# Two-layer transformer block with attention, pooling, dense feed-forward and mixture of experts

A Trainium2 kernel in raw Bass, and a series of changes to it. Each change is traced through the code, then its result is given.

The kernel runs two layers on 256 tokens: norms, attention and a dense feed-forward, then a mixture of 8 experts whose weights pass through a ring of 6 `raw` slots. Each engine has its own instruction stream, and semaphores such as `multiplied`, `sq_done` and `hid_ready_m` order them. In an expert round the scalar and vector engines split each of the 42 weight units into `whi` and `wlo`, and the tensor engine multiplies them into PSUM banks. For each of the 7 blocks of a round the scalar engine applies `Silu` to a gate bank and writes one half of `sg`; the vector engine multiplies that half with the up bank into `hid` and increments `hid_ready_m`. The tensor engine then transposes `hid` and applies the down projection; in block 0 it scatters the previous round's result, which the vector engine adds back to `x`.

## The inputs

The reference program's inputs, by name, type and shape:

~~~text
x: float32 [1, 256, 1024]
ev_norm_mix: float32 [1, 1024]
ev_w_in: float32 [1, 1024, 928]
ev_pool_w: float32 [1, 4, 128, 128]
ev_pool_scale: float32 [1, 4, 128]
ev_q_norm: float32 [1, 256]
ev_w_q_up: float32 [1, 256, 768]
ev_kv_norm: float32 [1, 128]
ev_w_kv_up: float32 [1, 128, 1024]
ev_w_out: float32 [1, 1024, 1024]
ev_norm_ffn: float32 [1, 1024]
ev_ffn_w_gate: float32 [1, 1024, 2816]
ev_ffn_w_up: float32 [1, 1024, 2816]
ev_ffn_w_down: float32 [1, 2816, 1024]
od_norm_mix: float32 [1, 1024]
od_w_in: float32 [1, 1024, 2560]
od_rel_bias: float32 [1, 8, 257]
od_sgu_norm_g: float32 [1, 4, 128]
od_sgu_norm_b: float32 [1, 4, 128]
od_sgu_w: float32 [1, 4, 128, 128]
od_sgu_b: float32 [1, 4, 128]
od_w_out: float32 [1, 1024, 1024]
od_norm_ffn: float32 [1, 1024]
od_router: float32 [1, 1024, 8]
od_moe_w_gate: float32 [1, 8, 1024, 3584]
od_moe_w_up: float32 [1, 8, 1024, 3584]
od_moe_w_down: float32 [1, 8, 3584, 1024]
final_norm: float32 [1024]
~~~

## The kernel

This version passes the check below. Parts that the changes do not touch are left out, as marked.

~~~python
from contextlib import ExitStack
import numpy as np
import concourse.bass as bass
from concourse import mybir
F32 = mybir.dt.float32
F32R = mybir.dt.float32r
I32 = mybir.dt.int32
ALU = mybir.AluOpType
ACT = mybir.ActivationFunctionType
AX = mybir.AxisListType.X
P = 128
D = 1024
KD = D // P
SEQ = 256
TC = SEQ // P
HEADS = 8
EPS = 1e-6
NEG = -1e30
POOL_G, POOL_W = 4, (2, 4, 8, 16)
PAD = 16
A_W = 512
QR, KVR, ROPE = 256, 128, 32
LAT = QR + KVR + ROPE
NOPE, VD, DQ = 64, 64, 96
HR = ROPE // 2
FF = 2816
HD = 64
REL = 128
NE = 8
EFF = 3584
UNIT = 2048
RAW = 6
SPLIT = 3
FFS = FF // 256
U_EVEN = 2 + 1 + 1 + 2 + 4
U_FFN = 3 * FFS
U_ODD = 10 + 4
U_DENSE = U_EVEN + U_FFN + U_ODD
JB = EFF // 512
U_EXP = 6 * JB
MORE = 3
ROUNDS = NE + MORE
assert U_EXP % RAW == 0 and U_EXP % SPLIT == 0
CONSTS = {}
_at = 0
for _n, _w in (("ident", P), ("tri", P), ("ones", P), ("causal", P), ("iota", P), ("mask0", P), ("mask1", 2 * P),
               ("cos", TC * HR), ("sin", TC * HR), ("invcnt", POOL_G * PAD), ("low", NE * NE), ("eidx", NE), ("eps", 1)):
    CONSTS[_n] = (_at, _at + _w)
    _at += _w
N_CONST = _at
PARAMS = {}
_at = 0
for _n, _w in (("g_mix0", KD), ("g_ffn0", KD), ("g_mix1", KD), ("g_ffn1", KD), ("pool_scale", POOL_G), ("q_norm", 2),
               ("kv_norm", 1), ("router", KD * NE), ("pool_w", POOL_G * P), ("sgu_w", POOL_G * P)):
    PARAMS[_n] = (_at, _at + _w)
    _at += _w
N_PARAM = _at
ROWS = {}
_at = 0
for _n, _w in (("sgu_b", 512), ("sgu_g", 512), ("sgu_nb", 512), ("g_ffn1", D), ("g_final", D)):
    ROWS[_n] = (_at, _at + _w)
    _at += _w
N_ROW = _at
U_ODD0 = U_EVEN + U_FFN
PT_TILES = [(0, h, 0) for h in range(HEADS)] + [(1, h, kc) for h in range(HEADS) for kc in range(2)]
PT_BANK = (6, 7, 0, 1, 2, 3)
def FFN_GATE(step):
    return U_EVEN + (0 if step == 0 else 3 * step - 1)
def UP_END(j):
    return 3 if j == 0 else 6 * j + 1
def HT_AT(j):
    return min(6 * j + 7, U_EXP - 1)
def constants():
    c = np.zeros((P, N_CONST), np.float32)
    def put(name, value):
        a, b = CONSTS[name]
        c[:, a:b] = np.asarray(value, np.float32).reshape(P, b - a) if np.ndim(value) else value
    p, r = np.arange(P)[:, None], np.arange(P)[None, :]
    put("ident", p == r)
    put("tri", p < r)
    put("ones", 1.0)
    put("causal", p <= r)
    put("iota", np.broadcast_to(r, (P, P)))
    keys = np.arange(2 * P)[None, :]
    put("mask0", np.where(r // 64 <= p // 64, 0.0, NEG))
    put("mask1", np.where(keys // 64 <= (P + p) // 64, 0.0, NEG))
    inv = (np.float32(1.0) / np.power(np.float32(10000.0), np.arange(0, ROPE, 2, dtype=np.float32) / np.float32(ROPE))).astype(np.float32)
    ang = (np.arange(SEQ, dtype=np.float32)[:, None] * inv[None, :]).astype(np.float32).astype(np.float64)
    put("cos", np.cos(ang).reshape(TC, P, HR).transpose(1, 0, 2).reshape(P, -1))
    put("sin", np.sin(ang).reshape(TC, P, HR).transpose(1, 0, 2).reshape(P, -1))
    t = np.arange(PAD)
    put("invcnt", np.broadcast_to(np.stack([1.0 / np.minimum(t + 1, w) for w in POOL_W]).reshape(1, -1), (P, POOL_G * PAD)))
    e = np.arange(NE)
    put("low", np.broadcast_to((e[None, :] < e[:, None]).reshape(1, -1), (P, NE * NE)))
    put("eidx", np.broadcast_to(e[None, :], (P, NE)))
    put("eps", EPS)
    return c
def build(nc, t):
    ctx = ExitStack()
    with ctx:
        def sb(stack, name, shape, dt=F32):
            return stack.enter_context(nc.sbuf_tensor(name, shape, dt))
        def sem(name):
            return ctx.enter_context(nc.semaphore(name))
        raw = sb(ctx, "raw", [P, RAW, UNIT])
        cst = sb(ctx, "cst", [P, N_CONST])
        prm = sb(ctx, "prm", [P, N_PARAM])
        rows = sb(ctx, "rows", [P, N_ROW])
        x = sb(ctx, "x", [P, TC, D])
        xn = sb(ctx, "xn", [P, TC, D])
        hT = sb(ctx, "hT", [P, KD, SEQ])
        ms = sb(ctx, "ms", [P, 5, TC])
        mse = sb(ctx, "mse", [P, 5, TC])
        std = sb(ctx, "std", [P, 5, TC])
        rstd = sb(ctx, "rstd", [P, 5, TC])
        lg = sb(ctx, "lg", [P, TC, NE])
        gt = sb(ctx, "gt", [P, TC * NE, NE])
        eq = sb(ctx, "eq", [P, TC * NE, NE])
        rank = sb(ctx, "rank", [P, TC, NE])
        chosen = sb(ctx, "chosen", [P, TC, NE])
        first = sb(ctx, "first", [P, TC, NE])
        second = sb(ctx, "second", [P, TC, NE])
        v1 = sb(ctx, "v1", [P, TC])
        v2 = sb(ctx, "v2", [P, TC])
        dv = sb(ctx, "dv", [P, TC])
        ev = sb(ctx, "ev", [P, TC])
        w1 = sb(ctx, "w1", [P, TC])
        w2 = sb(ctx, "w2", [P, TC])
        gates = sb(ctx, "gates", [P, TC, NE])
        tmp8 = sb(ctx, "tmp8", [P, TC, NE])
        pos = sb(ctx, "pos", [P, TC, NE])
        cnt = sb(ctx, "cnt", [P, NE])
        over = sb(ctx, "over", [P, NE])
        kx = sb(ctx, "kx", [P, NE])
        pairs = sb(ctx, "pairs", [P, NE, NE])
        mj = sb(ctx, "mj", [P, MORE, NE])
        info_f = sb(ctx, "info_f", [P, 1 + MORE])
        info = sb(ctx, "info", [P, 1 + MORE], I32)
        slot_of = sb(ctx, "slot_of", [P, ROUNDS + 1, TC])
        gate_of = sb(ctx, "gate_of", [P, ROUNDS + 1, TC])
        dense = ExitStack()
        mixT = sb(dense, "mixT", [P, KD, SEQ])
        bias0 = sb(dense, "bias0", [P, HEADS, P])
        bias1 = sb(dense, "bias1", [P, HEADS, SEQ])
        qT = sb(dense, "qT", [P, HEADS, SEQ])
        kT = sb(dense, "kT", [P, HEADS, SEQ])
        S0 = sb(dense, "S0", [P, HEADS, P])
        S1 = sb(dense, "S1", [P, HEADS, SEQ])
        PT = sb(dense, "PT", [P, 3 * HEADS, P])
        vv = sb(dense, "vv", [P, TC, HEADS * VD])
        att = sb(dense, "att", [P, TC, HEADS * VD])
        mx = sb(dense, "mx", [P, TC, HEADS])
        nmx = sb(dense, "nmx", [P, TC, HEADS])
        sums = sb(dense, "sums", [P, TC, HEADS])
        rec = sb(dense, "rec", [P, TC, HEADS])
        even = ExitStack()
        lat = sb(even, "lat", [P, TC, LAT])
        lms = sb(even, "lms", [P, 2, TC])
        lmse = sb(even, "lmse", [P, 2, TC])
        lstd = sb(even, "lstd", [P, 2, TC])
        lrstd = sb(even, "lrstd", [P, 2, TC])
        latn = sb(even, "latn", [P, TC, QR + KVR])
        kr96 = sb(even, "kr96", [P, TC, DQ])
        ropek = sb(even, "ropek", [P, 4, TC, HR])
        latT = sb(even, "latT", [P, 3, SEQ])
        qq = sb(even, "qq", [P, TC, HEADS, DQ])
        ropeq = sb(even, "ropeq", [P, 4, TC * HEADS, HR])
        apad = sb(even, "apad", [P, POOL_G, PAD + SEQ])
        win1 = sb(even, "win1", [P, POOL_G, PAD + SEQ])
        win2 = sb(even, "win2", [P, POOL_G, PAD + SEQ])
        pooled = sb(even, "pooled", [P, POOL_G, SEQ])
        early = sb(even, "early", [P, POOL_G, PAD])
        even.close()
        odd = ExitStack()
        silu0 = sb(odd, "silu0", [P, 2, 2 * SEQ])
        hid0 = sb(odd, "hid0", [P, 2, 2 * SEQ])
        gv = sb(odd, "gv", [P, TC * POOL_G, P])
        gmean = sb(odd, "gmean", [P, TC * POOL_G])
        gsq = sb(odd, "gsq", [P, TC * POOL_G, P])
# ... lines 180 to 202 left out
        B = [ctx.enter_context(nc.psum_tensor(f"bank{i}", [P, 512], F32)) for i in range(8)]
        def C(name):
            a, b = CONSTS[name]
            return cst[:, a:b]
        def PR(name):
            a, b = PARAMS[name]
            return prm[:, a:b]
        def RW(name):
            a, b = ROWS[name]
            return rows[:, a:b]
# ... lines 213 to 216 left out
        x_ready = sem("x_ready")
        sq_done, mse_ready, std_ready = sem("sq_done"), sem("mse_ready"), sem("std_ready")
        xn_ready, xT_done = sem("xn_ready"), sem("xT_done")
        hT_act, hT_dve = sem("hT_act"), sem("hT_dve")
# ... lines 221 to 239 left out
        placeT_done, place_ready = sem("placeT_done"), sem("place_ready")
        g_done, u_done, sg_ready_m, hid_ready_m = sem("g_done"), sem("u_done"), sem("moe_silu_ready"), sem("moe_hid_ready")
        hT_done_m, ht_hi_ready, ht_ready = sem("moe_hidT_done"), sem("ht_hi_ready"), sem("ht_ready")
        y_done, y_hi_ready, y_ready, y_zeroed = sem("y_done"), sem("y_hi_ready"), sem("y_ready"), sem("y_zeroed")
# ... lines 244 to 246 left out
        def rows_of(w, r0, nk, c0, c1):
            return w[r0:r0 + nk * P, c0:c1].rearrange("(k p) n -> p k n", p=P)
# ... lines 249 to 274 left out
        def expert_unit(kind, e, j, half):
            w = t["od_moe_w_" + kind]
            if kind == "down":
                r0 = j * 512 + half * 256
                return w[bass.ds(e, 1), r0:r0 + 256, :].rearrange("e (k p) n -> p (e k) n", p=P)
            return w[bass.ds(e, 1), half * 512:half * 512 + 512, j * 512:j * 512 + 512].rearrange("e (k p) n -> p (e k) n", p=P)
        order = []
        for j in range(JB):
            order += [("gate", j, 0), ("gate", j, 1), ("up", j, 0), ("up", j, 1)]
            if j:
                order += [("down", j - 1, 0), ("down", j - 1, 1)]
        order += [("down", JB - 1, 0), ("down", JB - 1, 1)]
        assert len(order) == U_EXP
        def landed(unit, rnd=0):
            n = unit // RAW + 1
            return raw_in[unit % RAW], 16 * (U_EXP // RAW) * rnd + 16 * n
        block = ctx.enter_context(nc.Block())
        @block.sync
        def _(sp):
# ... lines 294 to 305 left out
            def expert(e, rnd, peeled):
                for n, (kind, j, half) in enumerate(order):
                    if peeled and n < RAW:
                        sp.wait_ge(multiplied, U_DENSE - RAW + n + 1)
                    else:
                        sp.wait_ge(lo_ready, rnd * U_EXP + n - RAW + 1)
                    u = U_DENSE + n
                    src = expert_unit(kind, e, j, half)
                    dst = raw[:, u % RAW, :].rearrange("p (k n) -> p k n", k=src.shape[1])
                    sp.dma_start(dst, src).then_inc(raw_in[u % RAW], 16)
# ... lines 316 to 326 left out
            for c in range(TC):
                sp.wait_ge(final_ready, c + 1)
                sp.dma_start(t["out"].rearrange("b (c p) d -> p (b c) d", p=P)[:, c, :], xn[:, c, :]).then_inc(out_done, 16)
            sp.wait_ge(out_done, 16 * TC)
        @block.gpsimd
        def _(pool):
# ... lines 333 to 359 left out
            for c in range(TC):
                pool.tensor_tensor(xn[:, c, :], xn[:, c, :], RW("g_ffn1"), ALU.mult).then_inc(hg_ready, 1)
        @block.tensor
        def _(pe):
# ... lines 364 to 367 left out
            def take(k, w):
                n = unit_no[0]
                unit_no[0] += 1
                s, v = landed(n)
                pe.wait_ge(s, v)
                return raw[:, n % RAW, 0:k * w].rearrange("p (k n) -> p k n", k=k)
            def norm(layer):
                for c in range(TC):
                    pe.wait_ge(xn_ready, TC * layer + c + 1)
                    for k in range(KD):
                        last = tr(B[k // 2][:, (k % 2) * SEQ + c * P:(k % 2) * SEQ + c * P + P], xn[:, c, k * P:(k + 1) * P], ident)
                    last.then_inc(xT_done, 1)
                pe.wait_ge(hT_act, 4 * (layer + 1))
                pe.wait_ge(hT_dve, 4 * (layer + 1))
            def tokens_major(banks, width):
                for half in range(2):
                    w = take(4, width)
                    for c in range(TC):
                        for k in range(4):
                            last = mm(banks[c][:, 0:width], hT[:, half * 4 + k, c * P:(c + 1) * P], w[:, k, :],
                                      start=(half == 0 and k == 0), stop=(half == 1 and k == 3))
                    last.then_inc(multiplied, 1)
            def features_major(bank):
                w = take(KD, 256)
                for m in range(2):
                    for k in range(KD):
                        last = mm(bank[:, m * SEQ:(m + 1) * SEQ], w[:, k, m * P:(m + 1) * P], hT[:, k, :], start=(k == 0), stop=(k == KD - 1))
                last.then_inc(multiplied, 1)
            def project_out():
                for n in range(4):
                    w = take(2, D)
                    for k in range(2):
                        for c in range(TC):
                            for half in range(2):
                                last = mm(B[2 * c + half][:, :], mixT[:, 2 * n + k, c * P:(c + 1) * P], w[:, k, half * 512:(half + 1) * 512],
                                          start=(n == 0 and k == 0), stop=(n == 3 and k == 1))
                    last.then_inc(multiplied, 1)
            def scores(q_of, k_of):
                for h in range(HEADS):
                    last = mm(B[h // 4][:, (h % 4) * P:(h % 4 + 1) * P], q_of(h)[:, 0:P], k_of(h)[:, 0:P], start=True, stop=True)
                last.then_inc(s_done, 1)
                for h in range(HEADS):
                    last = mm(B[2 + h // 2][:, (h % 2) * SEQ:(h % 2 + 1) * SEQ], q_of(h)[:, P:SEQ], k_of(h)[:, 0:SEQ], start=True, stop=True)
                last.then_inc(s_done, 1)
            def values(layer):
                for b in range(6):
                    pe.wait_ge(exp_done, 16 * layer + (4 * (b + 1) if b < 2 else 8 + 2 * (b - 1)))
                    for n, (c, h, kc) in enumerate(PT_TILES[4 * b:4 * b + 4]):
                        src = S0[:, h, :] if c == 0 else S1[:, h, kc * P:(kc + 1) * P]
                        last = tr(B[PT_BANK[b]][:, n * P:(n + 1) * P], src, ident)
                    last.then_inc(pt_done, 1)
                for c in range(TC):
                    pe.wait_ge(pt_act, 3 * layer + (1 if c == 0 else 3))
                    pe.wait_ge(pt_dve, 3 * layer + (1 if c == 0 else 3))
                    for h in range(HEADS):
                        for kc in range(c + 1):
                            n = h if c == 0 else HEADS + 2 * h + kc
                            last = mm(B[6 + c][:, h * VD:(h + 1) * VD], PT[:, n, :], vv[:, kc, h * VD:(h + 1) * VD], start=(kc == 0), stop=(kc == c))
                    last.then_inc(pv_done, 1)
# ... lines 427 to 487 left out
            def down(step):
                w = take(2, D)
                pe.wait_ge(hid_ready, step + 1)
                for m in range(2):
                    for c in range(TC):
                        for half in range(2):
                            last = mm(B[2 * c + half][:, :], hid0[:, step % 2, m * SEQ + c * P:m * SEQ + (c + 1) * P], w[:, m, half * 512:(half + 1) * 512],
                                      start=(step == 0 and m == 0), stop=(step == FFS - 1 and m == 1))
                last.then_inc(multiplied, 1)
# ... lines 497 to 534 left out
            mm(B[1][:, NE:2 * NE], tri, chosen[:, 1, :], start=True, stop=False)
            mm(B[1][:, NE:2 * NE], ones, chosen[:, 0, :], start=False, stop=True)
            mm(B[1][:, 2 * NE:3 * NE], ones, chosen[:, 0, :], start=True, stop=False)
            mm(B[1][:, 2 * NE:3 * NE], ones, chosen[:, 1, :], start=False, stop=True).then_inc(pos_done, 1)
            pe.wait_ge(route_ready, 1)
            rounds = pe.value_load(info[0:1, 0:1], min_val=NE, max_val=ROUNDS)
            def gather(rnd):
                pe.wait_ge(pick_ready, rnd * 4 + 4)
                for k in range(KD):
                    n = 0
                    for part in (h_hi, h_lo):
                        for c in range(TC):
                            last = mm(B[4 + k // 4][:, (k % 4) * P:(k % 4 + 1) * P], part[:, c, k * P:(k + 1) * P], pickr[:, c, :],
                                      start=(n == 0), stop=(n == 3))
                            n += 1
                    if k % 4 == 3:
                        last.then_inc(gathered, 1)
            def scatter(rnd):
                pe.wait_ge(y_ready, rnd * 2 + 2)
                pe.wait_ge(place_ready, rnd + 1)
                for c in range(TC):
                    for half in range(2):
                        mm(B[4 + 2 * c + half][:, :], place[:, c, :], y_hi[:, half * 512:(half + 1) * 512], start=True, stop=False)
                        mm(B[4 + 2 * c + half][:, :], place[:, c, :], y_lo[:, half * 512:(half + 1) * 512], start=False, stop=True).then_inc(scattered, 1)
            pe.wait_ge(h_hi_ready, 2)
            pe.wait_ge(h_lo_ready, 2)
            gather(0)
            with pe.Fori(0, rounds) as rnd:
                def unit(n):
                    pe.wait_ge(lo_ready, rnd * U_EXP + (n + 1))
                    u = n % SPLIT
                    return whi[:, u, :], wlo[:, u, :]
                def product(bank, a_hi, a_lo, w_hi, w_lo, first, last):
                    mm(bank, a_hi, w_hi, start=first, stop=False)
                    mm(bank, a_hi, w_lo, start=False, stop=False)
                    return mm(bank, a_lo, w_hi, start=False, stop=last)
                def project(bank, n):
                    for half in range(2):
                        hi, lo = unit(n + half)
                        for k in range(4):
                            kk = 4 * half + k
                            last = product(bank[:, :], xe_hi[:, kk, :], xe_lo[:, kk, :], hi[:, k * 512:(k + 1) * 512], lo[:, k * 512:(k + 1) * 512],
                                           kk == 0, kk == KD - 1)
                        last.then_inc(multiplied, 1)
                def project_down(j, n):
                    pe.wait_ge(ht_ready, rnd * JB + (j + 1))
                    for part in range(2):
                        hi, lo = unit(n + part)
                        for m in range(2):
                            f = 2 * part + m
                            for half in range(2):
                                a = m * D + half * 512
                                last = product(B[half][:, :], ht_hi[:, j % 2, f, :], ht_lo[:, j % 2, f, :], hi[:, a:a + 512], lo[:, a:a + 512],
                                               j == 0 and f == 0, j == JB - 1 and f == 3)
                        last.then_inc(multiplied, 1)
                def transpose_hidden(j):
                    pe.wait_ge(hid_ready_m, rnd * JB + (j + 1))
                    for f in range(4):
                        last = tr(B[6][:, f * P:(f + 1) * P], hid[:, j % 2, f * P:(f + 1) * P], ident)
                    last.then_inc(hT_done_m, 1)
                n = 0
                pe.wait_ge(xe_ready, rnd * 2 + 2)
                for j in range(JB):
                    if j == 1:
                        pe.wait_ge(added, rnd * 4 + 2)
                    if j >= 2:
                        pe.wait_ge(hid_ready_m, rnd * JB + (j - 1))
                    project(B[2 + 2 * (j % 2)], n)
                    n += 2
                    if j:
                        transpose_hidden(j - 1)
                    project(B[3 + 2 * (j % 2)], n)
                    n += 2
                    if j == 0:
                        scatter(rnd)
                        pe.wait_ge(added, rnd * 4 + 4)
                        for c in range(TC):
                            last = tr(B[7][:, c * P:(c + 1) * P], pick[:, c, :], ident)
                        last.then_inc(placeT_done, 1)
                    else:
                        project_down(j - 1, n)
                        n += 2
                transpose_hidden(JB - 1)
                gather(rnd + 1)
                project_down(JB - 1, n)
            scatter(rounds)
        @block.scalar
        def _(act):
            A = nc.scalar.activation
            steps = [0]
            def chain(ins):
                steps[0] += 1
                ins.then_inc(achain, 1)
                act.wait_ge(achain, steps[0])
            def mean_square(layer):
                act.wait_ge(x_in, 16)
                if layer:
                    act.wait_ge(x_ready, 4 * layer if layer < 4 else 12)
                for c in range(TC):
                    A(xn[:, c, :], x[:, c, :], ACT.Square, scale=D ** -0.5, accum_out=ms[:, layer, c:c + 1]).then_inc(sq_done, 1)
                act.wait_ge(mse_ready, layer + 1)
                A(std[:, layer, :], mse[:, layer, :], ACT.Sqrt).then_inc(std_ready, 1)
            def norm(layer, gain):
                mean_square(layer)
                act.wait_ge(xT_done, TC * (layer + 1))
                for k in range(4):
                    A(hT[:, k, :], B[k // 2][:, (k % 2) * SEQ:(k % 2 + 1) * SEQ], ACT.Copy, scale=PR(gain)[:, k:k + 1]).then_inc(hT_act, 1)
            def softmax(layer):
                for c in range(TC):
                    act.wait_ge(mx_ready, TC * layer + c + 1)
                    for h in range(HEADS):
                        s = S0[:, h, :] if c == 0 else S1[:, h, :]
                        A(s, s, ACT.Exp, bias=nmx[:, c, h:h + 1], accum_out=sums[:, c, h:h + 1]).then_inc(exp_done, 1)
                    if c == 0:
                        probs_out(layer, 1)
                probs_out(layer, 3)
                probs_out(layer, 5)
            def probs_out(layer, b):
                act.wait_ge(pt_done, 6 * layer + b + 1)
                A(PT[:, 4 * b:4 * b + 4, :], B[PT_BANK[b]][:, :].rearrange("p (n q) -> p n q", n=4), ACT.Copy).then_inc(pt_act, 1)
            def mix_out(layer, c0):
                act.wait_ge(attT_done, layer + 1)
                A(mixT[:, c0 + 2:c0 + 4, :], B[1][:, :].rearrange("p (m t) -> p m t", m=2), ACT.Copy).then_inc(attT_ready, 1)
            act.wait_ge(params_in, 16)
            norm(0, "g_mix0")
            act.wait_ge(multiplied, 2)
            for c in range(TC):
                A(lat[:, c, :], B[4 + c][:, 0:LAT], ACT.Copy).then_inc(lat_copied, 1)
            act.wait_ge(lat_copied, 2)
            for c in range(TC):
                A(latn[:, c, 0:QR], lat[:, c, 0:QR], ACT.Square, scale=QR ** -0.5, accum_out=lms[:, 0, c:c + 1]).then_inc(lsq_done, 1)
                A(latn[:, c, QR:QR + KVR], lat[:, c, QR:QR + KVR], ACT.Square, scale=KVR ** -0.5, accum_out=lms[:, 1, c:c + 1]).then_inc(lsq_done, 1)
            act.wait_ge(lmse_ready, 1)
            A(lstd[:, :, :], lmse[:, :, :], ACT.Sqrt).then_inc(lstd_ready, 1)
            for b in range(2):
                act.wait_ge(multiplied, 3 + b)
                A(apad[:, 2 * b:2 * b + 2, PAD:], B[6 + b][:, :].rearrange("p (g t) -> p g t", g=2), ACT.Copy).then_inc(a_padded, 1)
            act.wait_ge(multiplied, 5)
            for c in range(TC):
                for half in range(2):
                    A(qq[:, c, half * 4:(half + 1) * 4, :], B[2 + 2 * c + half][:, 0:4 * DQ].rearrange("p (h d) -> p h d", h=4), ACT.Copy).then_inc(q_copied, 1)
            for b in range(4):
                if b == 0:
                    act.wait_ge(k_done, 1)
                if b == 2:
                    act.wait_ge(multiplied, 6)
                A(kT[0:NOPE, 2 * b:2 * b + 2, :], B[b][0:NOPE, :].rearrange("p (h t) -> p h t", h=2), ACT.Copy).then_inc(k_ready, 1)
            act.wait_ge(pool_done, 1)
            for g in range(POOL_G):
                A(mixT[:, g, :], B[6 + g // 2][:, (g % 2) * SEQ:(g % 2 + 1) * SEQ], ACT.Copy, scale=PR("pool_scale")[:, g:g + 1]).then_inc(pool_mixed, 1)
            softmax(0)
            mix_out(0, 4)
            norm(1, "g_ffn0")
            for step in range(FFS):
                act.wait_ge(multiplied, FFN_GATE(step) + 1)
                if step >= 2:
                    act.wait_ge(hid_ready, step - 1)
                A(silu0[:, step % 2, :], B[4 + 2 * (step % 2)][:, :], ACT.Silu).then_inc(silu_ready, 1)
            norm(2, "g_mix1")
            for b in range(2):
                act.wait_ge(multiplied, U_ODD0 + 3 + b)
                A(kT[:, 2 * b:2 * b + 2, :], B[2 + b][:, :].rearrange("p (m t) -> p m t", m=2), ACT.Copy).then_inc(ok_ready, 1)
            act.wait_ge(multiplied, U_ODD0 + 6)
            for c in range(TC):
                A(gv[:, c * POOL_G:(c + 1) * POOL_G, :], B[4 + c][:, :].rearrange("p (g d) -> p g d", g=POOL_G), ACT.Gelu_apprx_tanh).then_inc(gelu_gv, 1)
            act.wait_ge(gvar_ready, 1)
            A(gstd[:, :], gvar[:, :], ACT.Sqrt).then_inc(gstd_ready, 1)
            act.wait_ge(multiplied, U_ODD0 + 8)
            for c in range(TC):
                A(vv[:, c, :], B[6 + c][:, :], ACT.Copy).then_inc(ov_ready, 1)
            for b in range(2):
                act.wait_ge(multiplied, U_ODD0 + 9 + b)
                A(uT[:, 2 * b:2 * b + 2, :], B[b][:, :].rearrange("p (g t) -> p g t", g=2), ACT.Gelu_apprx_tanh).then_inc(gelu_u, 1)
            softmax(1)
            mix_out(1, 0)
            norm(3, "g_ffn1")
            act.wait_ge(dv_ready, 1)
            A(ev[:, :], dv[:, :], ACT.Exp).then_inc(ev_ready, 1)
            for c in range(TC):
                act.wait_ge(hg_ready, c + 1)
                A(h_hi[:, c, :], xn[:, c, :], ACT.Copy).then_inc(h_hi_ready, 1)
            act.wait_ge(route_ready, 1)
            rounds = act.value_load(info[0:1, 0:1], min_val=NE, max_val=ROUNDS)
            def packed_out(rnd):
                for b in range(2):
                    act.wait_ge(gathered, rnd * 2 + (b + 1))
                    A(xe_hi[:, 4 * b:4 * b + 4, :], B[4 + b][:, :].rearrange("p (k s) -> p k s", k=4), ACT.Copy).then_inc(xe_hi_ready, 1)
            def result_out():
                for half in range(2):
                    A(y_hi[:, half * 512:(half + 1) * 512], B[half][:, :], ACT.Copy).then_inc(y_hi_ready, 1)
            packed_out(0)
            with act.Fori(0, rounds) as rnd:
                for n in range(U_EXP):
                    s, v = landed(U_DENSE + n)
                    act.wait_ge(s, rnd * (16 * U_EXP // RAW) + v)
                    act.wait_ge(multiplied, rnd * U_EXP + (U_DENSE + n - SPLIT + 1))
                    A(whi[:, n % SPLIT, :], raw[:, (U_DENSE + n) % RAW, :], ACT.Copy).then_inc(hi_ready, 1)
                    if n == 1:
                        act.wait_ge(multiplied, rnd * U_EXP + U_DENSE)
                        act.wait_ge(y_zeroed, 2)
                        result_out()
                    for j in range(JB):
                        if n == UP_END(j) + 2:
                            act.wait_ge(multiplied, rnd * U_EXP + (U_DENSE + UP_END(j) - 1))
                            if j >= 2:
                                act.wait_ge(hid_ready_m, rnd * JB + (j - 1))
                            A(sg[:, j % 2, :], B[2 + 2 * (j % 2)][:, :], ACT.Silu).then_inc(sg_ready_m, 1)
                        if n == HT_AT(j):
                            act.wait_ge(hT_done_m, rnd * JB + (j + 1))
                            A(ht_hi[:, j % 2, :, :], B[6][:, :].rearrange("p (f s) -> p f s", f=4), ACT.Copy).then_inc(ht_hi_ready, 1)
                    if n == UP_END(0) + 2:
                        act.wait_ge(placeT_done, rnd + 1)
                        A(place[:, :, :], B[7][:, 0:TC * P].rearrange("p (c t) -> p c t", c=TC), ACT.Copy).then_inc(place_ready, 1)
                packed_out(rnd + 1)
            act.wait_ge(multiplied, rounds * U_EXP + U_DENSE)
            result_out()
            act.wait_ge(added, rounds * 4 + 4)
            mean_square(4)
        @block.vector
        def _(dve):
            V = nc.vector
            steps = [0]
            def chain(ins):
                steps[0] += 1
                ins.then_inc(dchain, 1)
                dve.wait_ge(dchain, steps[0])
            def rstd_of(layer):
                dve.wait_ge(sq_done, TC * (layer + 1))
                V.tensor_scalar(mse[:, layer, :], ms[:, layer, :], EPS, None, ALU.add).then_inc(mse_ready, 1)
                dve.wait_ge(std_ready, layer + 1)
                chain(V.reciprocal(rstd[:, layer, :], std[:, layer, :]))
            def norm(layer, gain):
                rstd_of(layer)
                for c in range(TC):
                    V.tensor_scalar(xn[:, c, :], x[:, c, :], rstd[:, layer, c:c + 1], None, ALU.mult).then_inc(xn_ready, 1)
                dve.wait_ge(xT_done, TC * (layer + 1))
                for k in range(4, KD):
                    V.tensor_scalar(hT[:, k, :], B[k // 2][:, (k % 2) * SEQ:(k % 2 + 1) * SEQ], PR(gain)[:, k:k + 1], None, ALU.mult).then_inc(hT_dve, 1)
            def masked_scores(layer, scale, mask_of):
                for c in range(TC):
                    dve.wait_ge(s_done, TC * layer + c + 1)
                    dst, nk = (S0, P) if c == 0 else (S1, SEQ)
                    per = 512 // nk
                    for b in range(HEADS // per):
                        last = V.scalar_tensor_tensor(dst[:, b * per:(b + 1) * per, :], B[2 * c + b][:, :].rearrange("p (h k) -> p h k", h=per),
                                                      scale, mask_of(c, b * per, (b + 1) * per), ALU.mult, ALU.add)
                    chain(last)
                    chain(V.tensor_reduce(mx[:, c, :], dst[:, :, :], AX, ALU.max))
                    V.tensor_scalar(nmx[:, c, :], mx[:, c, :], -1.0, None, ALU.mult).then_inc(mx_ready, 1)
            def probs_out(layer, b):
                dve.wait_ge(pt_done, 6 * layer + b + 1)
                V.tensor_copy(PT[:, 4 * b:4 * b + 4, :], B[PT_BANK[b]][:, :].rearrange("p (n q) -> p n q", n=4)).then_inc(pt_dve, 1)
            def attention_out(layer, c0):
                probs_out(layer, 0)
                probs_out(layer, 2)
                probs_out(layer, 4)
                for c in range(TC):
                    dve.wait_ge(exp_done, 16 * layer + 8 * (c + 1))
                    chain(V.reciprocal(rec[:, c, :], sums[:, c, :]))
                    dve.wait_ge(pv_done, TC * layer + c + 1)
                    V.tensor_tensor(att[:, c, :].rearrange("p (h d) -> p h d", h=HEADS), B[6 + c][:, :].rearrange("p (h d) -> p h d", h=HEADS),
                                    rec[:, c, :].unsqueeze(2).broadcast_to([P, HEADS, VD]), ALU.mult).then_inc(att_ready, 1)
                dve.wait_ge(attT_done, layer + 1)
                V.tensor_copy(mixT[:, c0:c0 + 2, :], B[0][:, :].rearrange("p (m t) -> p m t", m=2)).then_inc(attT_ready, 1)
            def residual(units):
                dve.wait_ge(multiplied, units)
                for c in range(TC):
                    for half in range(2):
                        xs = x[:, c, half * 512:(half + 1) * 512]
                        V.tensor_tensor(xs, B[2 * c + half][:, :], xs, ALU.add).then_inc(x_ready, 1)
            def rotate(buf, x1, x2, cos, sin, ready):
                V.tensor_tensor(buf[0], x1, cos, ALU.mult)
                V.tensor_tensor(buf[1], x2, sin, ALU.mult)
                V.tensor_tensor(buf[2], x2, cos, ALU.mult)
                chain(V.tensor_tensor(buf[3], x1, sin, ALU.mult))
                return buf
# ... lines 811 to 962 left out
            def picks(rnd):
                for c in range(TC):
                    col = slot_of[:, bass.ds(rnd, 1), c]
                    V.tensor_scalar(pick[:, c, :], C("iota"), col, None, ALU.is_equal).then_inc(pick_ready, 1)
                    V.tensor_scalar(pickr[:, c, :], C("iota"), col, None, ALU.is_equal).then_inc(pick_ready, 1)
            def packed_out(rnd):
                for b in range(2):
                    dve.wait_ge(xe_hi_ready, rnd * 2 + (b + 1))
                    V.tensor_tensor(xe_lo[:, 4 * b:4 * b + 4, :], B[4 + b][:, :].rearrange("p (k s) -> p k s", k=4),
                                    xe_hi[:, 4 * b:4 * b + 4, :].bitcast(F32), ALU.subtract).then_inc(xe_ready, 1)
            def result_out(rnd):
                for half in range(2):
                    dve.wait_ge(y_hi_ready, rnd * 2 + (half + 1))
                    cols = slice(half * 512, (half + 1) * 512)
                    V.tensor_tensor(y_lo[:, cols], B[half][:, :], y_hi[:, cols].bitcast(F32), ALU.subtract).then_inc(y_ready, 1)
            def add_back(rnd):
                for c in range(TC):
                    for half in range(2):
                        dve.wait_ge(scattered, rnd * 4 + (2 * c + half + 1))
                        xs = x[:, c, half * 512:(half + 1) * 512]
                        V.scalar_tensor_tensor(xs, B[4 + 2 * c + half][:, :], gate_of[:, bass.ds(rnd, 1), c], xs, ALU.mult, ALU.add).then_inc(added, 1)
            picks(0)
            for c in range(TC):
                dve.wait_ge(h_hi_ready, c + 1)
                V.tensor_tensor(h_lo[:, c, :], xn[:, c, :], h_hi[:, c, :].bitcast(F32), ALU.subtract).then_inc(h_lo_ready, 1)
            packed_out(0)
            with dve.Fori(0, rounds) as rnd:
                for n in range(U_EXP):
                    dve.wait_ge(hi_ready, rnd * U_EXP + (n + 1))
                    V.tensor_tensor(wlo[:, n % SPLIT, :], raw[:, (U_DENSE + n) % RAW, :], whi[:, n % SPLIT, :].bitcast(F32), ALU.subtract).then_inc(lo_ready, 1)
                    if n == 1:
                        result_out(rnd)
                    for j in range(JB):
                        if n == UP_END(j) + 2:
                            dve.wait_ge(sg_ready_m, rnd * JB + (j + 1))
                            dve.wait_ge(multiplied, rnd * U_EXP + (U_DENSE + UP_END(j) + 1))
                            V.tensor_tensor(hid[:, j % 2, :], sg[:, j % 2, :], B[3 + 2 * (j % 2)][:, :], ALU.mult).then_inc(hid_ready_m, 1)
                        if n == HT_AT(j):
                            dve.wait_ge(ht_hi_ready, rnd * JB + (j + 1))
                            V.tensor_tensor(ht_lo[:, j % 2, :, :], B[6][:, :].rearrange("p (f s) -> p f s", f=4),
                                            ht_hi[:, j % 2, :, :].bitcast(F32), ALU.subtract).then_inc(ht_ready, 1)
                    if n == UP_END(0) + 2:
                        add_back(rnd)
                    if n == UP_END(JB - 1):
                        dve.wait_ge(placeT_done, rnd + 1)
                        picks(rnd + 1)
# ... lines 1009 to 1012 left out
            for c in range(TC):
                V.scalar_tensor_tensor(xn[:, c, :], x[:, c, :], rstd[:, 4, c:c + 1], RW("g_final"), ALU.mult, ALU.mult).then_inc(final_ready, 1)
def kernel(**inputs):
    from concourse import bacc
    from concourse.bass_utils import run_bass_kernel_spmd
    a = {k: np.asarray(v) for k, v in inputs.items()}
    def column(v):
        return v.reshape(-1, P).T
# ... lines 1021 to 1036 left out
    for name, v in arrays.items():
        v = np.ascontiguousarray(v)
        feeds[f"in_{name}"] = v
        t[name] = nc.dram_tensor(f"in_{name}", v.shape, mybir.dt.from_np(v.dtype), kind="ExternalInput").ap()
    t["out"] = nc.dram_tensor("out_0", (1, SEQ, D), F32, kind="ExternalOutput").ap()
# ... lines 1042 to 1045 left out
~~~

## The check

Each version is built for the chip and then run in the instruction-level simulator with its race detector on. The run must end, and the outputs must be finite and agree with the reference within bounds. A version can fail by a data race (a PSUM bank conflict among them), a semaphore race, a deadlock, NaN or inf, wrong values, a read of memory that it has not written, or a refusal by the build. The simulator fills memory that was never written with NaN and refuses most reads of bytes that still belong to an earlier tile.

## Change 1, to the kernel above

~~~diff
--- before.py
+++ after.py
@@ -595,9 +595,11 @@
                 n = 0
                 pe.wait_ge(xe_ready, rnd * 2 + 2)
                 for j in range(JB):
-                    if j == 1:
+                    if j == 0:
+                        pe.wait_ge(hid_ready_m, rnd * JB)
+                    elif j == 1:
                         pe.wait_ge(added, rnd * 4 + 2)
-                    if j >= 2:
+                    else:
                         pe.wait_ge(hid_ready_m, rnd * JB + (j - 1))
                     project(B[2 + 2 * (j % 2)], n)
                     n += 2
@@ -736,8 +738,7 @@
                     for j in range(JB):
                         if n == UP_END(j) + 2:
                             act.wait_ge(multiplied, rnd * U_EXP + (U_DENSE + UP_END(j) - 1))
-                            if j >= 2:
-                                act.wait_ge(hid_ready_m, rnd * JB + (j - 1))
+                            act.wait_ge(hid_ready_m, rnd * JB + max(j - 1, 0))
                             A(sg[:, j % 2, :], B[2 + 2 * (j % 2)][:, :], ACT.Silu).then_inc(sg_ready_m, 1)
                         if n == HT_AT(j):
                             act.wait_ge(hT_done_m, rnd * JB + (j + 1))
~~~

The change adds a `hid_ready_m` wait for `rnd * JB` on the tensor engine before the first `project` of a round, and makes the scalar engine wait on `hid_ready_m` before every `Silu` into `sg`. Two things are to be checked: whether every new wait can be met in each round without a cycle among engines, and whether `B[2]` and `sg` are reused only after the previous round's reads.

`transpose_hidden(JB - 1)` stands near the end of each trip and waits for `hid_ready_m` at `rnd * JB + (j + 1)`, which is 7 above the trip's start. The vector engine increments it once per block, 7 per trip, so the next trip's `rnd * JB` names a count that the tensor engine has already seen; in trip 0 it is 0. On the scalar engine `max(j - 1, 0)` asks nothing of the present trip at `j` of 0 and 1. The last increment needed is the product at `n` = 39 of the previous trip, fed by a `Silu` earlier in the scalar stream. From `j` = 2 the value is unchanged and covers block `j - 2`. No wait depends on an instruction behind it.

`B[2]` is last read by the `Silu` of block 6. The product of that block waits on `sg_ready_m`, reads `sg`, then increments `hid_ready_m`. A count of 7 per finished trip therefore means that the `Silu` has left `B[2]`, and that `sg` half 0 (block 6) and half 1 (block 5) have been read. Both reuses are ordered.

Verdict: it passes the check.

Result: the version passed the check.

## Change 2, to the kernel above

~~~diff
--- before.py
+++ after.py
@@ -736,8 +736,7 @@
                     for j in range(JB):
                         if n == UP_END(j) + 2:
                             act.wait_ge(multiplied, rnd * U_EXP + (U_DENSE + UP_END(j) - 1))
-                            if j >= 2:
-                                act.wait_ge(hid_ready_m, rnd * JB + (j - 1))
+                            act.wait_ge(hid_ready_m, rnd * JB + max(j - 1, 0))
                             A(sg[:, j % 2, :], B[2 + 2 * (j % 2)][:, :], ACT.Silu).then_inc(sg_ready_m, 1)
                         if n == HT_AT(j):
                             act.wait_ge(hT_done_m, rnd * JB + (j + 1))
~~~

The change makes the scalar engine wait on `hid_ready_m` before every `Silu` into `sg`, with `rnd * JB` as the value for the first two blocks. Two things are to be checked: whether the tensor engine's `project` into `B[2]` at `j == 0` is ordered after the previous round's reads of that bank, and whether the vector engine reaches `rnd * JB` without needing the waiting `Silu`.

The tensor engine's trip ends with `transpose_hidden(JB - 1)`, `gather(rnd + 1)` and `project_down(JB - 1, n)`; the next trip's first `project` into `B[2]` stands behind them in its stream. That transpose waits for `hid_ready_m` at `rnd * JB + 7`. The seventh increment is the vector engine's product of block 6, which had waited for `sg_ready_m` at `rnd * JB + 7`, so the `Silu` reading `B[2]` had completed. The write at `j == 0` is thus ordered after the previous round's reads without a wait of its own.

On the scalar engine the first `Silu` of a trip sits at `n` = 5, after a `multiplied` wait for `rnd * U_EXP + 59`. Those two new units follow the transpose in the tensor stream, so 7 increments per finished trip are already there when the added wait is reached. The last of them needed `multiplied` at 95 above the previous trip's `rnd * U_EXP` (57 + 38) and the `Silu` at `n` = 39 of that trip. Neither needs the waiting `Silu`; in trip 0 the value is 0.

Verdict: it passes the check.

Result: the version passed the check.

## Change 3, on top of change 1

~~~diff
--- before.py
+++ after.py
@@ -738,7 +738,8 @@
                     for j in range(JB):
                         if n == UP_END(j) + 2:
                             act.wait_ge(multiplied, rnd * U_EXP + (U_DENSE + UP_END(j) - 1))
-                            act.wait_ge(hid_ready_m, rnd * JB + max(j - 1, 0))
+                            if j >= 2:
+                                act.wait_ge(hid_ready_m, rnd * JB + (j - 1))
                             A(sg[:, j % 2, :], B[2 + 2 * (j % 2)][:, :], ACT.Silu).then_inc(sg_ready_m, 1)
                         if n == HT_AT(j):
                             act.wait_ge(hT_done_m, rnd * JB + (j + 1))
~~~

The change makes the scalar engine's `hid_ready_m` wait before `Silu` conditional on `j >= 2` again, while the tensor engine keeps its wait at `j == 0`. Two things are to be checked: whether the `multiplied` wait orders the writes of `sg` at `j` of 0 and 1 after the previous round's reads, and whether the tensor engine's wait for `rnd * JB` can always be met.

`act.wait_ge(multiplied, rnd * U_EXP + (U_DENSE + UP_END(j) - 1))` asks for 59 above `rnd * U_EXP` at `j` = 0 and 63 at `j` = 1: 57 dense units plus 2 or 6 units of this trip. The tensor engine makes these increments on matmuls that stand behind `pe.wait_ge(hid_ready_m, rnd * JB)`. With 7 increments per trip, that count means every product of the previous trip has finished, including block 6, which read `sg` half 0, and block 5, which read half 1. The scalar engine therefore writes either half after its last reader, through `multiplied` alone. From `j` = 2 it waits for `rnd * JB + (j - 1)`, which includes block `j - 2`, the previous reader of the same half.

The tensor engine's own wait for `rnd * JB` comes after `transpose_hidden(JB - 1)` of the preceding trip, which waited for that same number. It is already satisfied on arrival, and in trip 0 the number is 0. The wait cannot block, and no cycle forms.

Verdict: it passes the check.

Result: the version passed the check.

## Change 4, on top of change 1

This one passes the check and is taken as given; later changes start from it.

~~~diff
--- before.py
+++ after.py
@@ -113,6 +113,7 @@
         mse = sb(ctx, "mse", [P, 5, TC])
         std = sb(ctx, "std", [P, 5, TC])
         rstd = sb(ctx, "rstd", [P, 5, TC])
+        junk = sb(ctx, "junk", [P, D])
         lg = sb(ctx, "lg", [P, TC, NE])
         gt = sb(ctx, "gt", [P, TC * NE, NE])
         eq = sb(ctx, "eq", [P, TC * NE, NE])
~~~

## Change 5, on top of change 4

~~~diff
--- before.py
+++ after.py
@@ -634,7 +634,7 @@
                 if layer:
                     act.wait_ge(x_ready, 4 * layer if layer < 4 else 12)
                 for c in range(TC):
-                    A(xn[:, c, :], x[:, c, :], ACT.Square, scale=D ** -0.5, accum_out=ms[:, layer, c:c + 1]).then_inc(sq_done, 1)
+                    A(junk[:, :], x[:, c, :], ACT.Square, scale=D ** -0.5, accum_out=ms[:, layer, c:c + 1]).then_inc(sq_done, 1)
                 act.wait_ge(mse_ready, layer + 1)
                 A(std[:, layer, :], mse[:, layer, :], ACT.Sqrt).then_inc(std_ready, 1)
             def norm(layer, gain):
~~~

The change sends the elementwise output of the `Square` in `mean_square` to `junk` instead of `xn[:, c, :]`, keeping the accumulated sum in `ms`. Two things are to be checked: whether successive writes of `junk`, for both values of `c` and across layers, need no wait between them, and whether the vector engine's writes of `xn` stay ordered after all earlier reads of `xn`.

`TC` is 2, so `mean_square` issues two `Square` activations per layer, and both name `junk[:, :]`, the same 1024 floats per partition. In layer 0 the scalar engine waits for `x_in`, skips the `x_ready` wait, issues `c` = 0, and issues `c` = 1 with no wait between. The first increments `sq_done`, but the scalar engine does not wait on that before the second. The Trainium skill's ScalarE page measures back-to-back ACTIVATEs as overlapping by about 93 ns, so issue order does not finish the first write. Across layers there is order: `mse_ready` follows `sq_done` at `TC * (layer + 1)`. Within the layer there is none. The version it starts from wrote `xn[:, c, :]`, disjoint for each `c`.

In `norm` the vector engine waits for `xT_done` before its `hT` writes, so its next layer's write of `xn` follows the tensor engine's reads.

The two diffs give `junk` a declaration and this write, no reader, and the sums go to separate columns of `ms`; a chip's results would not be harmed. The checker still reports two unordered writes of `junk`: a data race in layer 0.

Verdict: it fails with a data race.

Result: the version failed with a data race.

~~~text
RaceCondition: Single-core race (core 0)
WRITE(junk) without proper synchronization with prior op WRITE(junk) which is Activation instruction #1, but this WRITE is only synchronized with Activation instructions through #0.
Prior Instruction I-2808 : ACT Activation wait:S[x_in]>=16 out=[dt.float32@junk_set:[[1024, 128], [1, 1024]], dt.float32@ms_set:[[10, 128], [1, 1]]] in=[dt.float32@x_set:[[2048, 128], [1, 1024]], 0, 0.03125, 0] func=ActivationFunctionType.Square  update:S[sq_done]++1
Current Instruction I-2809 : ACT Activation out=[dt.float32@junk_set:[[1024, 128], [1, 1024]], dt.float32@ms_set+1:[[10, 128], [1, 1]]] in=[dt.float32@x_set+1024:[[2048, 128], [1, 1024]], 0, 0.03125, 0] func=ActivationFunctionType.Square  update:S[sq_done]++1
~~~
